# A change to a kernel

A Trainium2 kernel in raw Bass. Each change is traced through the code before it is run; then its result is given, and at the end why.

## The inputs

From the reference program:

~~~python
D_MODEL = 2048
BATCH = 1
SEQ = 256
DEPTH = 1
D_MIX = D_MODEL
SSD_WIDTH = D_MIX // 2
ATT_WIDTH = D_MIX - SSD_WIDTH
SSD_HEAD_DIM = 64
SSD_HEADS = SSD_WIDTH // SSD_HEAD_DIM
SSD_GROUPS = 2
SSD_STATE = 128
SSD_CHUNK = 128
CONV_WIDTH = 4
CONV_CH = SSD_WIDTH + 2 * SSD_GROUPS * SSD_STATE
ATT_HEAD_DIM = 64
ATT_HEADS = ATT_WIDTH // ATT_HEAD_DIM
ATT_KV_HEADS = 4
ATT_GROUP = ATT_HEADS // ATT_KV_HEADS
KV_WIDTH = ATT_KV_HEADS * ATT_HEAD_DIM
CMP_BLOCK = 32
CMP_STRIDE = 16
CMP_HIDDEN = 256
SEL_BLOCK = 64
N_SELECT = 16
WINDOW = 512
Q_BLOCK = 128
N_BRANCH = 3
ROPE_THETA = 500000.0
ROPE_DIM = ATT_HEAD_DIM // 4
D_FF = -((-8 * D_MODEL) // (3 * 256)) * 256
NORM_EPS = 1e-6
NEG_INF = -1e30
FORCE_SCORE = 1e4
IN_WIDTHS = (SSD_WIDTH, CONV_CH, SSD_HEADS, ATT_WIDTH, KV_WIDTH, KV_WIDTH, KV_WIDTH, KV_WIDTH, KV_WIDTH, KV_WIDTH, ATT_HEADS * N_BRANCH)
D_IN = sum(IN_WIDTHS)
A_HEAD_DIM = 128
A_WIDTH = D_MODEL // 2
A_HEADS = A_WIDTH // A_HEAD_DIM
A_CHUNK = 64
def setup_inputs(seed=0):
    out = dict(first_inputs(seed))
    for name, value in second_inputs(seed + 1).items():
        if name != "x":
            out[name + "_2"] = value
    return out
def setup_inputs(seed=0):
    import zlib
    import numpy as np
    out = dict(_drawn_inputs(seed))
    spreads = {}
    factors = {'conv_b': 3.892,
     'cmp_pe_k': 8.0,
     'b_fox_f_2': 6.386,
     'hgrn_norm_w_2': 6.011,
     'norm_mix_post_2': 3.464,
     'norm_ffn_pre_2': 3.327,
     'norm_ffn_post_2': 4.973}
    for name, (base, spread) in spreads.items():
        noise = np.random.default_rng([zlib.crc32(name.encode()), seed]).standard_normal(out[name].shape)
        drawn = base * np.exp(spread * noise) if base else spread * noise
        out[name] = jnp.asarray(drawn.astype(out[name].dtype))
    for name, factor in factors.items():
        out[name] = (out[name] * factor).astype(out[name].dtype)
    return out
~~~

## The kernel

This version passes the check below. Parts that the changes do not touch are left out, as marked.

~~~python
import numpy as np
import concourse.bass as bass
from concourse import mybir
from contextlib import ExitStack
P = 128
D = 2048
T = 256
KT = D // P
CH = 512
FF = 5632
NCH = FF // CH
GROUPS = [(0, 4), (4, 8), (8, 11)]
NRAW = 5
NSPL = 4
# ... lines 15 to 29 left out
class Engine:
    def __init__(self, sem):
        self.sem, self.n, self.queue, self.seen = sem, 0, [], {}
    def do(self, fn, inc=True):
        self.n += inc
        self.queue.append((fn, inc))
        return (self.sem, self.n)
    def wait(self, *marks):
        for m in marks:
            if m is not None and self.seen.get(m[0].name, 0) < m[1]:
                self.seen[m[0].name] = m[1]
                self.queue.append((m, None))
    def last(self):
        return (self.sem, self.n) if self.n else None
    def play(self, eng):
        for fn, inc in self.queue:
# ... lines 46 to 51 left out
def build(nc, ins, out, tap=None):
# ... lines 53 to 58 left out
    MUL, ADD, SUB, MAX, MIN = ALU.mult, ALU.add, ALU.subtract, ALU.max, ALU.min
    ctx = ExitStack()
    with ctx:
# ... lines 62 to 66 left out
        whi = sb("whi", [P, NSPL, 1024], R)
        wlo = sb("wlo", [P, NSPL, 1024], R)
# ... lines 69 to 71 left out
        scr = sb("scr", [P, 2, D])
# ... lines 73 to 76 left out
        WN = (nc.sbuf_bytes_remaining // 4 - 64) // 2 * 2
# ... lines 78 to 82 left out
        def C(name, rows=P):
            o, w = OFF[name]
            return cst[0:rows, o:o + w]
        V = Engine(sem("s_dve"))
        A = Engine(sem("s_act"))
        E = Engine(sem("s_pe"))
        S = Engine(sem("s_sp"))
# ... lines 90 to 93 left out
        s_out = sem("s_out")
# ... lines 95 to 117 left out
        def act(o, i, f=ACT.Copy, w=(), own=True, **kw):
            A.wait(*w)
            if own:
                A.wait(A.last())
            return A.do(lambda e: e.activation(o, i, f, **kw))
        def tt(o, a, b, op, w=(), own=True):
            V.wait(*w)
            if own:
                V.wait(V.last())
            return V.do(lambda e: e.tensor_tensor(o, a, b, op))
# ... lines 128 to 144 left out
        def tp(o, i, inc=False, w=()):
            E.wait(*w)
            k = i.shape[0]
            return E.do(lambda e: e.transpose(o, i, C("ident")[0:k, 0:k]), inc)
# ... lines 149 to 166 left out
        def item(name, src, kind, ks, ncols, opnd="x", rawonly=False):
            items.append(dict(name=name, src=src, kind=kind, ks=ks, nc=ncols, op=opnd, raw=rawonly))
        def kpairs(a, b):
            return [[k, k + 1] for k in range(a, b, 2)]
        w_in1, w_n1, cmp1, w_outd, gu1, dn1 = (ins[n] for n in ("w_in1", "w_n1", "cmp1", "w_out1", "gu1", "dn1"))
        names = ["k", "q0", "q1", "v", "c", "x0", "x1", "x2", "z0", "z1"]
        kinds = dict(k="feat", q="feat", v="tok", c="feat", x="feat", z="tok")
        for n, nm in enumerate(names):
            item("1" + nm, w_in1[n], kinds[nm[0]], kpairs(0, KT), CH)
            if nm == "v":
                item("1g", w_n1, "thin", [list(range(KT))], 64)
            if nm == "x0":
                item("1mk", cmp1[0], "cmp", [list(range(4 * u, 4 * u + 4)) for u in range(4)], 256, rawonly=True)
                item("1mv", cmp1[1], "cmp", [list(range(4 * u, 4 * u + 4)) for u in range(4)], 256, rawonly=True)
        for c in range(4):
            item(f"1oa{c}", w_outd[c][4:8], "tok", kpairs(0, 8), CH, "h")
        for c in range(4):
            item(f"1os{c}", w_outd[c][0:4], "tok", kpairs(8, 16), CH, "h")
        def ffn_items(b, gu, dn):
            for g, (c0, c1) in enumerate(GROUPS):
                for c in range(c0, c1):
                    item(f"{b}fg{c}", gu[0][c], "tok", kpairs(0, KT), CH)
                    item(f"{b}fu{c}", gu[1][c], "tok", kpairs(0, KT), CH)
                for c in range(4):
                    item(f"{b}fd{g}_{c}", dn[c][2 * c0:2 * c1], "tok", kpairs(0, 4 * (c1 - c0)), CH, "h")
        ffn_items(1, gu1, dn1)
        w_in2 = ins["w_in2"]
        names = (["af0", "af1", "aq0", "aq1", "ai0", "ai1", "ag0", "ag1", "bq0", "bq1", "bk0", "bk1", "bv0", "bv1"]
                 + [f"ga{c}" for c in range(4)] + [f"gb{c}" for c in range(4)])
        for n, nm in enumerate(names):
            item("2" + nm, w_in2[n], "feat" if nm[:2] in ("af", "aq", "bq", "bk") else "tok", kpairs(0, KT), CH)
            if nm == "bv1":
                item("2bf", ins["w_n2"], "thin", [list(range(KT))], 8)
        for c in range(4):
            item(f"2ua{c}", ins["w_up"][0][c], "tok", kpairs(0, 8), CH)
        for c in range(4):
            item(f"2ub{c}", ins["w_up"][1][c], "tok", kpairs(8, 16), CH)
        for c in range(4):
            item(f"2o{c}", ins["w_o"][c], "tok", kpairs(0, KT), CH, "h")
        ffn_items(2, ins["gu2"], ins["dn2"])
        units = []
        for it in items:
# ... lines 209 to 215 stand in the diff
                if j >= NRAW:
                    old = units[j - NRAW]
                    if "freed" not in old:
                        return
                    S.wait(*old["freed"])
                u = units[j]
                slot = j % NRAW
                S.queue.append((lambda e, u=u, slot=slot: e.dma_start(raw[:, slot, 0:u["n"]], u["src"]).then_inc(s_raw[slot], 16), False))
                u["landed"] = (s_raw[slot], 16 * (j // NRAW + 1))
                state["dma"] += 1
        split_free = [None] * NSPL
        def pump_split(upto):
            while state["split"] <= min(upto, len(units) - 1):
                j = state["split"]
                state["split"] += 1
                u = units[j]
# ... lines 232 to 239 stand in the diff
                lo = tt(wlo[:, s, 0:n], raw[:, r, 0:n], whi[:, s, 0:n].bitcast(F), SUB, w=(hi, split_free[s]), own=False)
                u["hi"], u["lo"] = hi, lo
                split_free[s] = None
                u["freed"] = (hi, lo)
                pump_dma()
        pair_free = [[], []]
        opnd_ready = {"x": [None] * KT, "h": [None] * KT}
        opnds = {"x": (xhi, xlo), "h": (hhi, hlo)}
        later = []
        def due(n):
            for t in [t for t in later if t[0] <= n]:
                later.remove(t)
                t[1]()
        pe_units = [0]
        pair_at = [0]
        held = []
        def run_item(it, evac, defer=False):
            pair = pair_at[0] % 2
            pair_at[0] += 1
            banks = [ps[:, 2 * pair, :], ps[:, 2 * pair + 1, :]]
            hi_t, lo_t = opnds[it["op"]]
            nU = len(it["ks"])
            ncol = it["nc"]
            for ui in range(nU):
                gi = it["first"] + ui
                u = units[gi]
                pump_split(gi + NSPL - 1)
                pump_dma()
                if ui == 0:
                    E.wait(*pair_free[pair])
                if it["raw"]:
                    E.wait(u["landed"])
                    w4 = raw[:, gi % NRAW, 0:u["n"]].rearrange("p (k n) -> p k n", n=ncol)
                    kv = 0 if it["name"] == "1mk" else 1
                    for kk, k in enumerate(u["ks"]):
                        last = mm(banks[0][0:60, 0:256], flat[:, kv, k, :], w4[:, kk, :], start=(k == 0), stop=(k == 15),
                                  inc=(kk == len(u["ks"]) - 1), w=flat_ready if kk == 0 else ())
# ... lines 277 to 332 left out
        def flush():
            for t in list(later):
                later.remove(t)
                t[1]()
# ... lines 337 to 347 left out
        ones = C("OS")[:, 0:128]
        class Row:
            def __init__(self, width, chunks):
                self.width, self.parts, self.rs, self.m = width, small(2, chunks), small(2), None
            def add(self, tb, c, src, w):
                self.m = act(junk[:, 0:src.shape[1]], src, ACT.Square, accum_out=self.parts[:, tb, c:c + 1], w=w)
            def finish(self):
                p, r = self.parts, self.rs
                m = self.m
                if p.shape[2] > 1:
                    m = vdo(lambda e: e.reduce_sum(r, p, AX), w=(m,))
                else:
                    m = vcopy(r, p[:, :, 0], w=(m,))
                m = ts(r, r, 1.0 / self.width, EPS, MUL, ADD, w=(m,))
                m = act(r, r, ACT.Sqrt, w=(m,))
                self.m = vdo(lambda e: e.reciprocal(r, r), w=(m,))
                return self.m
        def warm(src, w=()):
            act(junk[:, 1:2], src, ACT.Sqrt, w=w)
        RB2 = RB[:, :].unsqueeze(1).to_broadcast([P, 2, T])
        def spread(rs, w):
# ... lines 369 to 373 left out
            for tb in range(2):
                m = mm(pb[:, tb * 128:tb * 128 + 128], rsq[:, tb, :], C("ident"), inc=(tb == 1), w=(m,))
# ... lines 376 to 379 left out
        def evac_split(dst, k, pb, m, wcols, prior):
            hi_t, lo_t = opnds[dst]
            A.wait(*prior)
            V.wait(*prior)
            if wcols is None:
# ... lines 385 to 387 left out
            else:
                for j in range(2):
                    hi = act(hi_t[:, k + j, :], pb[:, j * 256:j * 256 + 256], w=(m,), scale=wcols(k + j), own=False)
                for j in range(2):
                    lo = stt(lo_t[:, k + j, :], pb[:, j * 256:j * 256 + 256], wcols(k + j), hi_t[:, k + j, :].bitcast(F), MUL, SUB, w=(hi,))
            opnd_ready[dst][k] = opnd_ready[dst][k + 1] = (hi, lo)
            return (hi, lo)
        def tiles_T(dst, k, col, marks, wcols=None, prior=(), src=scr):
            b = B.get()
            pb = B.ap(b)
            for j in range(2):
                for tb in range(2):
                    m = tp(pb[:, j * 256 + tb * 128:j * 256 + tb * 128 + 128], src[:, tb, col + j * 128:col + j * 128 + 128],
                           inc=(j == 1 and tb == 1), w=marks)
            ms = evac_split(dst, k, pb, m, wcols, prior)
            B.put(b, *ms)
            return m
        G = W_(8192, 2, CH)
        Hb = W_(8192 + 1024, 2, CH)
        bcw = W_(WN - 512 - 2048, D)
        bc_n = [0]
        def load_bcw(i, marks):
            def go():
                S.wait(*marks)
                S.queue.append((lambda e: e.dma_start(bcw, ins["wb"][i]).then_inc(s_bc, 16), False))
# ... lines 413 to 416 left out
        def ffn(b, acc_first, row, done, side=None, before=()):
            dst = h if b == 1 else scr
            def ev_gate(it, banks, last):
                ms = []
                for tb in range(2):
                    ms.append(act(G[:, tb, :], banks[tb], ACT.Silu, w=(last, fst.get("g_free"), row.m) + tuple(before), scale=row.rs[:, tb:tb + 1]))
                fst["g"] = ms[-1]
                return ms
            def ev_up(it, banks, last):
# ... lines 426 to 431 left out
                def transposes():
                    for j in range(0, 4, 2):
                        fst["h_free"] = tiles_T("h", 4 * (c - g0) + j, j * 128, (ms[-1],), prior=(fst.get("down"),), src=Hb)
                later.append((pe_units[0] + 2, transposes))
                return ms
            def ev_down(it, banks, last):
                c = int(it["name"].split("_")[1])
# ... lines 439 to 466 left out
        hid = W_(15232, 2, 2, 60)
# ... lines 468 to 474 left out
        hidT = W_(19536, 2, 256)
# ... lines 476 to 489 left out
        R1 = {}
# ... lines 491 to 528 left out
        def rope(src, dst, ntile, ready):
            pend = None
            for t in list(range(0, ntile, 2)) + [None]:
                if pend is not None:
                    b, m, p = pend
                    rv = RT[:, 0:512].rearrange("p (a b) -> p a b", a=2)
                    tt(dst[:, p:p + 2, :], src[:, p:p + 2, :], bc(C("cos"), 1, [P, 2, T]), MUL, w=ready)
                    m = tt(rv, B.ap(b).rearrange("p (a b) -> p a b", a=2), bc(C("sin"), 1, [P, 2, T]), MUL, w=(m,), own=False)
                    B.put(b, m)
                    R1["rope"] = tt(dst[:, p:p + 2, :], dst[:, p:p + 2, :], rv, ADD)
                if t is not None:
                    b = B.get()
                    m = mm(B.ap(b), C("perm"), src[:, t:t + 2, :].rearrange("p a b -> p (a b)"), inc=True, w=ready)
                    pend = (b, m, t)
                yield
        def attend(tasks):
# ... lines 545 to 550 left out
            for i in range(n + 5):
# ... lines 552 to 565 left out
                if 1 <= i < n + 1:
# ... lines 567 to 569 left out
                    mk = C("cm")[:, 256 - Kn:256]
                    V.wait(t["sm"], sx_free[j % 2])
                    for r in range(t["nh"]):
                        t["sx"] = V.do(lambda e, r=r, pb=pb, mn=mn, mk=mk, Kn=Kn, sc=t["scale"], sx=sx: e.tensor_tensor_reduce(
                            out=sx[:, r * Kn:r * Kn + Kn], in0=pb[:, r * Kn:r * Kn + Kn], in1=mk, scale=-sc, scalar=3e38,
# ... lines 575 to 603 left out
        def att_o(tb, hh):
            return scr[:, tb, 1024 + hh * 512:1024 + hh * 512 + 512].rearrange("p (h d) -> p h d", h=8)
        def attention1():
            E.wait(R1["rope"], R1["1v"])
            tasks = []
            def task(tb, hh, br, g, r0, nh, first, lastt):
# ... lines 610 to 612 left out
                    for r in range(nh):
                        m = mm(pb[:, r * Kn:r * Kn + Kn], qr[p0:p0 + 64, (g // 2) * 4 + r0 + r, tb * 128:tb * 128 + 128],
                               kr[p0:p0 + 64, br * 2 + g // 2, 0:Kn], inc=(r == nh - 1))
                    return m
                def values(po, pt):
                    for r in range(nh):
                        for kb in range(nb):
                            q = r * nb + kb
                            c = (4 * (g % 2) + r0 + r) * 64
                            m = mm(po[:, c:c + 64], pt[:, q * 128:q * 128 + 128], vt[:, kb, br * 256 + g * 64:br * 256 + g * 64 + 64],
                                   start=(kb == 0), stop=(kb == nb - 1), inc=(r == nh - 1 and kb == nb - 1))
                    return m
                t = dict(Kn=Kn, nh=nh, scale=0.125, scores=scores, values=values, new=first)
                if lastt:
                    n0 = len(tasks) + 1 - 8 // nh
                    def fin(po, pv, pm):
                        w8 = wgt[:, 0:8].rearrange("p (a b) -> p a b", b=nh)
                        z8 = zsum[:, n0:n0 + 8 // nh, 0:nh]
                        vdo(lambda e: e.reciprocal(w8, z8), w=(pm, R1["1g"]))
                        gv = gs[:, tb, :].rearrange("p (h b) -> p h b", b=3)[:, 8 * hh:8 * hh + 8, br + 1]
                        tt(wgt[:, 0:8], wgt[:, 0:8], gv, MUL)
                        o = att_o(tb, hh)
                        pv_ = po.rearrange("p (h d) -> p h d", h=8)
                        if br == 0:
                            tt(o, pv_, bc(wgt[:, 0:8], 2, [P, 8, 64]), MUL, w=(pv,))
                        else:
                            rt = RT[:, 0:512].rearrange("p (h d) -> p h d", h=8)
                            m = tt(rt, pv_, bc(wgt[:, 0:8], 2, [P, 8, 64]), MUL, w=(pv,))
                            tt(o, o, rt, ADD)
                    t["fin"] = fin
                tasks.append(t)
            for tb in range(2):
                nh = 4 if tb == 0 else 2
                for hh in range(2):
                    for br in range(2):
                        part = [(g, r0) for g in (2 * hh, 2 * hh + 1) for r0 in range(0, 4, nh)]
                        for x, (g, r0) in enumerate(part):
                            task(tb, hh, br, g, r0, nh, x == 0, x == len(part) - 1)
# ... lines 651 to 657 stand in the diff
            w2v = C("w2v").rearrange("p (a b) -> p a b", a=2)
            for ht in range(2):
                m = mm(pb[:, 0:60], w2k[:, ht, :], hid[:, 0, ht, :], start=(ht == 0), stop=(ht == 1), inc=(ht == 1), w=hs)
            a = act(kcT, pb[:, 0:60], w=(m,))
            B.put(b, a)
            for ht in range(2):
                vcopy(hrep[:, ht, :].rearrange("p (g r i) -> p g r i", g=4, r=4),
                      hid[:, 1, ht, :].rearrange("p (g i) -> p g i", g=4).unsqueeze(2).to_broadcast([P, 4, 4, 15]), w=hs)
            mh = V.last()
            for gp in range(2):
                b = B.get()
                pb = B.ap(b)
                for ht in range(2):
                    m = mm(pb[0:120, 0:64], hrep[:, ht, gp * 120:gp * 120 + 120], w2v[:, ht, :],
                           start=(ht == 0), stop=(ht == 1), inc=(ht == 1), w=(mh,))
                m = tt(BD[0:120, gp, :].rearrange("p (c d) -> p c d", c=8), bc(pb[0:120, 0:64], 1, [120, 8, 64]),
                       bc(C("bd", 120), 2, [120, 8, 64]), MUL, w=(m,))
                B.put(b, m)
            mbd = m
            mt = E.last()
            yield
            for tb in range(2):
                bs = [B.get(), B.get()]
                for par in range(2):
                    for g2 in range(2):
                        for r in range(4):
                            p0, g = par * 64, 2 * g2 + par
                            m = mm(B.ap(bs[par])[:, (4 * g2 + r) * 15:(4 * g2 + r) * 15 + 15], qf[p0:p0 + 64, g2 * 4 + r, tb * 128:tb * 128 + 128],
                                   kcT[p0:p0 + 64, g * 15:g * 15 + 15], inc=(g2 == 1 and r == 3), w=(a,))
                yield
                s = SX[:, 0:240].rearrange("p (h i) -> p h i", i=15)
                s4 = SX[:, 0:240].rearrange("p (a b c) -> p a b c", a=2, b=2)
                e = PMs[0][:, 0:240].rearrange("p (h i) -> p h i", i=15)
                cadd = C("cadd")[:, tb * 15:tb * 15 + 15]
                cmul = C("cmul")[:, tb * 15:tb * 15 + 15]
                for par in range(2):
                    ml = act(s4[:, :, par, :], B.ap(bs[par])[:, 0:120].rearrange("p (a c) -> p a c", a=2), w=(m,), scale=0.125)
                    B.put(bs[par], ml)
# ... lines 696 to 702 left out
                m = vdo(lambda e_: e_.reciprocal(t16a, t16a))
                gv = gs[:, tb, :].rearrange("p (h b) -> p h b", b=3)[:, :, 0]
                mw = tt(t16a, t16a, gv, MUL, w=(m, R1["1g"]))
                m = tt(e, e, bc(cmul, 1, [P, 16, 15]), MUL, w=(m,))
                yield
                b = B.get()
                pb = B.ap(b)
                for gp in range(2):
                    mt = tp(pb[0:120, gp * 128:gp * 128 + 128], PMs[0][:, gp * 120:gp * 120 + 120], inc=(gp == 1), w=(m,))
                m = act(PTs[0][0:120, 0:256], pb[0:120, 0:256], w=(mt,))
                B.put(b, m)
                yield
                for gp in range(2):
                    b = B.get()
                    pb = B.ap(b)
                    mo = mm(pb, PTs[0][0:120, gp * 128:gp * 128 + 128], BD[0:120, gp, :], inc=True, w=(m, mbd))
                    rt = RT[:, 0:512].rearrange("p (h d) -> p h d", h=8)
                    m2 = tt(rt, pb.rearrange("p (h d) -> p h d", h=8), bc(t16a[:, 8 * gp:8 * gp + 8], 2, [P, 8, 64]), MUL, w=(mo, mw))
                    B.put(b, m2)
                    tt(att_o(tb, gp), att_o(tb, gp), rt, ADD, w=(m2,))
                yield
        def flatten():
            pes = [C("pek"), C("pev")]
            for kv in range(2):
                for par in range(2):
                    p0 = par * 64
                    for jp in range(2):
                        for q in range(2):
                            for hq in range(2):
                                src = ckv[p0:p0 + 64, kv * 2 + hq, :].rearrange("p (i j) -> p i j", j=16)
                                c0 = (2 * hq + par) * 15
                                o = flat[jp * 64:jp * 64 + 64, kv, 8 * q:8 * q + 8, c0:c0 + 15]
                                i_ = src[:, q:q + 15, jp:16:2].rearrange("p i j -> p j i")
                                pe = pes[kv][p0:p0 + 64, 16 * q + jp:16 * q + 16:2].unsqueeze(2).to_broadcast([64, 8, 15])
                                m = tt(o, i_, pe, ADD, w=(R1["1c"],), own=False)
                    if kv == 1 and par == 1:
                        flat_ready.append(m)
# ... lines 740 to 746 stand in the diff
                for ht in range(2):
                    mt = tp(pb[:, ht * 60:ht * 60 + 60], hidT[0:60, kv, ht * 128:ht * 128 + 128], inc=(ht == 1), w=(m,))
                R1[it["name"]] = a = act(hid[:, kv, :, :], pb[:, 0:120].rearrange("p (a b) -> p a b", a=2), w=(mt,))
                B.put(b, a)
            later.append((pe_units[0] + 2, transposes))
            return [m]
        def ev_v(it, banks, last):
            ms = [act(vt[:, tb, :], banks[tb], w=(last, rowA.m), scale=rowA.rs[:, tb:tb + 1]) for tb in range(2)]
            R1[it["name"]] = ms[-1]
            return ms
        def ev_thin(then):
            def ev(it, banks, last):
                n = it["nc"]
                m = act(thin[0:n, :], banks[0][0:n, 0:T], w=(last,))
                def go():
                    b = B.get()
                    pb = B.ap(b)
                    for tb in range(2):
                        mt = tp(pb[:, tb * 64:tb * 64 + n], thin[0:n, tb * 128:tb * 128 + 128], inc=(tb == 1), w=(m,))
                    B.put(b, *then(it, [pb[:, 0:64], pb[:, 64:128]], mt))
                later.append((pe_units[0] + 2, go))
                return [m]
            return ev
        def ev_g1(it, banks, last):
            ms = []
            for tb in range(2):
                m = act(gs[:, tb, :], banks[tb][:, 16:64], ACT.Sigmoid, w=(last, rowA.m), scale=rowA.rs[:, tb:tb + 1])
            for tb in range(2):
                ms.append(stt(dt[:, tb, :], banks[tb][:, 0:16], rowA.rs[:, tb:tb + 1], C("dtb"), MUL, ADD, w=(m,)))
            d32 = dt.rearrange("p a b -> p (a b)")
            R1["1g"] = V.last()
            def then(m):
                e = act(ec[:, 0:16], C("alog"), ACT.Exp)
                m = ts(ec[:, 0:16], ec[:, 0:16], -1.0, None, MUL, w=(e,))
                R1["dt"] = tt(aa, dt, bc(ec[:, 0:16], 1, [P, 2, 16]), MUL, w=(m,))
            softplus(d32, d32, 32, (V.last(),), False, then)
            return ms
        def ev_conv(it, banks, last):
            n = int(it["name"][-1])
            ms = []
            cw = C("convw")
# ... lines 788 to 791 left out
            def taps(j):
                if j < 4:
                    t = n * 4 + j
                    first[j] = R1["tap0"] = act(xT[:, t, :], CT[:, j, :], ACT.Identity, scale=cw[:, t * 4 + 3:t * 4 + 4],
                                                bias=C("convb")[:, t:t + 1], w=(ms[1],), own=False)
# ... lines 797 to 806 left out
        def ev_z(it, banks, last):
            n = int(it["name"][-1])
            ms = [act(sz[:, tb, n * 512:n * 512 + 512], banks[tb], ACT.Silu, w=(last, rowA.m), scale=rowA.rs[:, tb:tb + 1]) for tb in range(2)]
# ... lines 810 to 821 left out
        def attention_T():
            R1["attended"] = marks = (V.last(), A.last(), E.last())
            yield
            for k in range(0, 8, 2):
                tiles_T("h", k, 1024 + k * 128, marks, prior=marks)
                yield
        def ssd():
# ... lines 829 to 832 left out
            for t in range(0, 12, 4):
                m = act(xT[:, t:t + 4, :], xT[:, t:t + 4, :], ACT.Silu, w=(R1["taps", 2],), own=False)
# ... lines 835 to 857 left out
            mm(pb[:, 0:16], C("OS")[:, 128:256], aa[:, 0, :], w=(R1["dt"],))
            m = mm(pb[:, 16:32], C("U"), aa[:, 1, :], inc=True)
# ... lines 860 to 885 left out
            mcb = tt(cbm, pb.rearrange("p (a b) -> p a b", a=4), bc(C("U"), 1, [P, 4, 128]), MUL, w=(m,))
            B.put(b, mcb)
            yield
            dsk = bc(C("dsk"), 2, [P, 16, 64])
# ... lines 890 to 895 left out
            mu, seg, me, mk, va, obs, segb = {}, {}, {}, {}, {}, {}, {}
            for i in range(-1, n + 5):
                if 0 <= i - 1 < n:
                    j = i - 1
                    b = segb[j]
                    me[j] = act(EE[:, j % 2, :, :], B.ap(b).rearrange("p (a b) -> p a b", a=4), ACT.Exp, w=(seg[j], mk.get(j - 2)), own=False)
                    B.put(b, me[j])
                if 0 <= i < n:
                    b = B.get()
                    segb[i] = b
                    seg[i] = mm(B.ap(b), C("OS")[:, 128:256], UA[:, i % 2, :, :].rearrange("p a b -> p (a b)"), inc=True, w=(mu[i],))
                if i >= 4 and i - 4 < n and part[i - 4][2] == 1:
# ... lines 908 to 912 left out
                    o = scr[:, c, g * 512:g * 512 + 512]
                    m = tt(o, yv, sz[:, c, g * 512:g * 512 + 512], MUL, w=(m, R1[f"1z{g}"]))
                    rowS.add(c, g, o, (m,))
                    if c == 1:
                        R1["yg", g] = m
                        if g == 1:
                            rowS.finish()
                if 0 <= i - 2 < n:
                    j = i - 2
                    g, c, _ = part[j]
                    mk[j] = tt(MM[:, j % 2, :, :], EE[:, j % 2, :, :], bc(cbm[:, 2 * c + g, :], 1, [P, 4, 128]), MUL,
                               w=(me[j], va.get(j - 2), mcb))
                if i + 1 < n:
                    g, c, hq = part[i + 1]
                    h0 = 8 * g + 4 * hq
                    mu[i + 1] = tt(UA[:, (i + 1) % 2, :, :], bc(C("U"), 1, [P, 4, 128]), bc(aa[:, c, h0:h0 + 4], 2, [P, 4, 128]), MUL,
                                   w=(seg.get(i - 1),))
                if 0 <= i - 3 < n:
# ... lines 931 to 934 left out
                    for r in range(4):
                        hd = 8 * g + 4 * hq + r
                        va[j] = mm(B.ap(obs[g, c])[:, (4 * hq + r) * 64:(4 * hq + r) * 64 + 64], MM[:, j % 2, r, :],
                                       xd[:, c, hd * 64:hd * 64 + 64], inc=(r == 3), w=(mk[j], mx))
                if i in (8, 12):
                    g = i == 12
                    for k in range(4 * g, 4 * g + 4, 2):
                        tiles_T("h", 8 + k, k * 128, (R1["yg", g],), wcols=lambda kk: C("snw")[:, kk - 8:kk - 7], prior=(R1["yg", g],))
# ... lines 943 to 950 left out
        DD = W_(S0 + 9728, 4, T)
# ... lines 952 to 956 left out
        def lower_bounds():
            l0, l1 = C("lb0"), C("lb1")
# ... lines 959 to 1012 left out
        gsil = scr[:, :, 1024:2048]
        def hgrn():
            E.wait(R1["2ai1"])
            for hg in range(2):
# ... lines 1017 to 1036 left out
                for li, m_ in enumerate(seq):
# ... lines 1038 to 1058 left out
                    elif m_ == 0:
                        for c in range(2):
                            B.put(bs[c], tt(AM[:, 4 * c:4 * c + 4, :], B.ap(bs[c]).rearrange("p (a b) -> p a b", a=4),
                                            bc(C("lev")[:, 0:128], 1, [P, 4, 128]), MUL, w=(m, am_free)))
                    else:
                        lix = 1 + LEVELS.index(m_)
                        mask = C("lev")[:, lix * 128:lix * 128 + 128].bitcast(I32)
# ... lines 1066 to 1087 left out
                for c in range(2):
                    pb = B.ap(bs[c])
                    pv = pb.rearrange("p (h d) -> p h d", h=4)
                    sq = DD.rearrange("p a b -> p (a b)")[:, 512 * c:512 * c + 512].rearrange("p (h d) -> p h d", h=4)
                    t4 = t16a[:, 4 * c:4 * c + 4]
                    a = act(sq, pv, ACT.Square, w=(m, V.last()))
                    vdo(lambda e, t4=t4, sq=sq: e.reduce_sum(t4, sq, AX), w=(a,))
# ... lines 1095 to 1097 left out
                    o = scr[:, c, h0 * 128:h0 * 128 + 512].rearrange("p (h d) -> p h d", h=4)
# ... lines 1099 to 1101 left out
            for c in range(2):
                R1["oa"] = tt(scr[:, c, 0:1024], scr[:, c, 0:1024], gsil[:, c, :], MUL, w=(R1["2ag1"],))
# ... lines 1104 to 1110 left out
        def ev_bf(it, banks, last):
            ms = []
            for tb in range(2):
                ms.append(stt(lf[:, tb, :], banks[tb][:, 0:8], rsB[:, tb:tb + 1], C("bfox"), MUL, ADD, w=(last, R1["rsB"])))
# ... lines 1115 to 1118 left out
        def fox():
# ... lines 1120 to 1127 left out
            def task(tb, h0, nh, first, lastt):
# ... lines 1129 to 1133 left out
                def prep(free):
                    m = tt(L0, bc(C("U"), 1, [P, nh, 128]), bc(lf[:, tb, h0:h0 + nh], 2, [P, nh, 128]), MUL, w=(free, R1["2bf"]))
# ... lines 1136 to 1138 left out
                def scores(pb):
                    for r in range(nh):
                        o = pb[:, r * Kn:r * Kn + Kn]
                        mm(o, bq[:, h0 + r, tb * 128:tb * 128 + 128], bk[:, h0 + r, 0:Kn], start=True, stop=False)
                        if tb:
                            mm(o[:, 0:128], LU[:, 1, r, :], C("OS")[:, 128:256], start=False, stop=False, w=lu)
                        m = mm(o, LU[:, 0, r, :], C("OS")[:, 256 - Kn:256], start=False, stop=True, inc=(r == nh - 1), w=lu)
# ... lines 1146 to 1154 left out
                t = dict(Kn=Kn, nh=nh, scale=1.0, prep=prep, scores=scores, values=values, new=first)
                if lastt:
                    n0, hq = len(tasks) + 1 - 4 // nh, h0 // 4
                    def fin(po, pv, pm):
# ... lines 1159 to 1161 left out
                        o = scr[:, tb, 1024 + hq * 512:1024 + hq * 512 + 512].rearrange("p (h d) -> p h d", h=4)
# ... lines 1163 to 1175 left out
                s_ = W[:, n * 1024 + tb * 512:n * 1024 + tb * 512 + 512]
                ms.append(tt(s_, s_, banks[tb], MUL, w=(last, R1[f"2ga{n}"])))
            return ms
        def ev_ub(it, banks, last):
            n = int(it["name"][-1])
            ms = []
            for tb in range(2):
                sa = W[:, n * 1024 + tb * 512:n * 1024 + tb * 512 + 512]
                s_ = W[:, 4096 + n * 1024 + tb * 512:4096 + n * 1024 + tb * 512 + 512]
                o = scr[:, tb, n * 512:n * 512 + 512]
                m = tt(s_, s_, banks[tb], MUL, w=(last, R1[f"2gb{n}"]))
                ms.append(m)
                R1[f"mg{n}"] = tt(o, s_, sa, ADD, w=(m, R1["o_T"]))
            def transposes():
                for j in range(0, 4, 2):
                    tiles_T("h", 4 * n + j, n * 512 + j * 128, (R1[f"mg{n}"],), prior=(R1[f"mg{n}"],))
            later.append((pe_units[0] + 2, transposes))
            return ms
        def ev_acc(dst, add, row=None):
            def ev(it, banks, last):
                n = int(it["name"][-1])
                ms = []
                for tb in range(2):
                    o = dst[:, tb, n * 512:n * 512 + 512]
                    ms.append(tt(o, o, banks[tb], ADD, w=(last,)) if add else act(o, banks[tb], w=(last,)))
                    if row is not None:
                        row.add(tb, n, o, (ms[-1],))
                R1["acc"] = ms[-1]
                if add:
                    V.wait(ms[-1])
                return ms
            return ev
        def ev_os(it, banks, last):
            n = int(it["name"][-1])
            ms = []
            for tb in range(2):
                o = h[:, tb, n * 512:n * 512 + 512]
                ms.append(stt(o, banks[tb], rowS.rs[:, tb:tb + 1], o, MUL, ADD, w=(last, rowS.m)))
# ... lines 1214 to 1225 stand in the diff
                later.append((pe_units[0] + delay, go))
            else:
                go()
        rowA, rowS, rowF, rowX, rowY, rowP, rowZ = Row(D, 4), Row(1024, 2), Row(D, 4), Row(D, 4), Row(D, 4), Row(D, 4), Row(D, 4)
        rowG = Row(D, 4)
        fwn = small(16)
        xt = scr[:, :, :].rearrange("p a b -> p (a b)").rearrange("p (k t) -> p k t", k=KT)
        n_c = [0]
        def load(sem_, o, i):
            n_c[0] += 1
            S.queue.append((lambda e: e.dma_start(o, i).then_inc(sem_, 16), False))
        pieces = [(0, 2), (2, 4), (4, 8), (8, 12), (12, 16)]
        s_xt = [sem(f"s_xt{i}") for i in range(5)]
        def load_xt(i):
            a, z = pieces[i]
            load(s_xt[i], xt[:, a:z, :], ins["xT"][:, a:z, :])
        vdo(lambda e: e.memset(junk[:, 0:1], 1.0))
        warm(junk[:, 0:1], (V.last(),))
        load(s_c, cst[:, 0:NPAR], ins["cst"][:, 0:NPAR])
        load_xt(0)
        pump_dma(1)
        load_xt(1)
        pump_dma(2)
        load_xt(2)
        pump_dma(4)
        load_xt(3)
        pump_dma(5)
        load_xt(4)
        A.wait((s_c, 16))
        V.wait((s_c, 16))
        def x_tiles(q):
            for k in range(*pieces[q]):
                w = C("anw")[:, k:k + 1]
                hi = act(xhi[:, k, :], xt[:, k, :], w=((s_xt[q], 16),), scale=w, own=False)
                lo = stt(xlo[:, k, :], xt[:, k, :], w, xhi[:, k, :].bitcast(F), MUL, SUB, w=(hi, (s_xt[q], 16)), own=False)
                opnd_ready["x"][k] = (hi, lo)
        def start_side():
            yield
            x_tiles(2)
            yield
            x_tiles(3)
            yield
            for tb in range(2):
                load(s_x, h[:, tb, :], ins["x"][tb])
            x_tiles(4)
            yield
            load(s_k, cst[:, NPAR:], ins["cst"][:, NPAR:])
            for _ in range(5):
                yield
            for tb in range(2):
                for c in range(4):
                    rowA.add(tb, c, h[:, tb, c * 512:c * 512 + 512], ((s_x, 32),))
                yield
            rowA.finish()
            yield
            E.wait((s_k, 16))
            V.wait((s_k, 16))
            A.wait((s_k, 16))
# ... lines 1284 to 1289 stand in the diff
        run(["1k"], ev_feat(kraw, None), side, defer=True)
        run(["1q0"], ev_feat(qf, None), side)
        for _ in side:
            pass
        assert not held
        run(["1q1"], ev_feat(qf, None), rope(kraw, kr, 4, (R1["1k"],)))
        run(["1v"], ev_v, rope(qf, qr, 8, (R1["1q1"],)))
        run(["1g"], ev_thin(ev_g1))
        att = attention1()
        run(["1c"], ev_feat(ckv, None), att)
        side = both(att, flatten())
        run(["1x0"], ev_conv, side)
        run(["1mk", "1mv"], ev_cmp, att)
        def second():
            yield from att
            yield from compressed()
            yield from attention_T()
            yield from ssd()
        side = second()
        run(["1x1", "1x2"], ev_conv, side)
        run(["1z0", "1z1"], ev_z, side)
        while opnd_ready["h"][7] is None:
            next(side)
        run([f"1oa{c}" for c in range(4)], ev_acc(h, True), side)
        before = (V.last(), A.last(), E.last())
        run([f"1os{c}" for c in range(4)], ev_os)
        mb = load_bcw(0, before)
        def done1(c, m):
            chunk_T(c, m, rowX, fwn)
        A.wait(tt(fwn, C("fnl"), C("nmp"), MUL))
        ffn(1, True, rowF, done1, before=before)
        lower_bounds()
        def x2():
            yield
            V.wait(mb)
            free = E.last()
            before = ()
            for tb in range(2):
                for c in range(4):
                    if before:
                        rowZ.add(*before)
                    o = h[:, tb, c * 512:c * 512 + 512]
                    m = stt(o, o, rowX.rs[:, tb:tb + 1], bcw[:, c * 512:c * 512 + 512], MUL, MUL, w=(rowX.m, free))
                    before = (tb, c, o, (m,))
                    yield
            rowZ.add(*before)
            yield
            m = rowZ.finish()
# ... lines 1338 to 1342 left out
            S.wait(m)
            S.queue.append((lambda e: e.dma_start(keep, h[:, :, :].rearrange("p a b -> p (a b)")).then_inc(s_keep, 16), False))
        keep = nc.dram_tensor("keep", (P, 2 * D), F, kind="Internal").ap()
        ones256 = C("OS")[:, 0:1].to_broadcast([P, T])
# ... lines 1347 to 1355 left out
        run(["2ag0", "2ag1"], ev_t1024(gsil, ACT.Silu), side)
        run(["2bq0", "2bq1"], ev_feat(bq, None, 128.0 ** -0.5), side)
        run(["2bk0", "2bk1"], ev_feat(bk, None), side)
        run(["2bv0", "2bv1"], ev_t1024(bv_), side)
        run(["2bf"], ev_thin(ev_bf), side)
        side = chain(side, fox())
        run([f"2ga{c}" for c in range(4)], ev_ga(0), side)
        run([f"2gb{c}" for c in range(4)], ev_ga(1), side)
        xdone = E.last()
        m = V.last()
        for k in range(0, 8, 2):
            tiles_T("x", k, k * 128, (R1["oa"],), wcols=lambda kk: C("hnw"), prior=(xdone,))
        for k in range(8, 16, 2):
            R1["o_T"] = tiles_T("x", k, k * 128, (R1["fox"],), prior=(xdone,))
        S.wait(R1["o_T"])
        S.queue.append((lambda e: e.dma_start(h[:, :, :].rearrange("p a b -> p (a b)"), keep).then_inc(s_keep, 16), False))
        mb = load_bcw(1, [V.last(), A.last(), E.last()])
        run([f"2ua{c}" for c in range(4)], ev_ua)
        run([f"2ub{c}" for c in range(4)], ev_ub)
        before = (V.last(), A.last(), E.last())
        def ev_o(it, banks, last):
            c = int(it["name"][-1])
            ms = []
            for tb in range(2):
                rowY.add(tb, c, banks[tb], (last,))
            sq = rowY.m
            if c == 3:
                V.wait((s_keep, 32))
                rowY.finish()
                for tb in range(2):
                    R1["post0"] = post(0, rowY, tb)
            for tb in range(2):
                ms.append(tt(scr[:, tb, c * 512:c * 512 + 512], banks[tb], bcw[:, c * 512:c * 512 + 512], MUL, w=(sq, mb)))
            return ms
        def post(c, row, tb):
            y, o = scr[:, tb, c * 512:c * 512 + 512], h[:, tb, c * 512:c * 512 + 512]
            return stt(o, y, row.rs[:, tb:tb + 1], o, MUL, ADD, w=(row.m,), own=False)
        run(["2o0", "2o1"], ev_o)
        warm(ones[:, 0:1])
        run(["2o2", "2o3"], ev_o)
# ... lines 1396 to 1425 stand in the diff
            @block.sync
            def _(e):
                S.play(e)
            @block.scalar
            def _(e):
                A.play(e)
            @block.vector
            def _(e):
                V.play(e)
            @block.tensor
            def _(e):
                E.play(e)
def constants():
    f = np.float32
    j = np.arange(128)
    c0 = OFF["ident"][0]
    c = np.zeros((128, NCST - c0), f)
    def put(name, a):
        o, w = OFF[name]
        c[:a.shape[0], o - c0:o - c0 + w] = a.reshape(a.shape[0], -1)
    put("ident", np.eye(128, dtype=f))
    put("U", (j[:, None] <= j[None, :]).astype(f))
    SU = (j[:, None] > j[None, :]).astype(f)
    put("OS", np.concatenate([np.ones((128, 128), f), SU], 1))
    d = j % 64
    perm = np.zeros((128, 128), f)
    for m in range(128):
        if d[m] < 8:
            perm[m + 8, m] = 1
        elif d[m] < 16:
            perm[m - 8, m] = 1
    put("perm", perm)
    put("cm", np.concatenate([np.zeros((128, 128), f), np.where(j[None, :] > j[:, None], f(NEG), f(0))], 1))
    lev = np.zeros((8, 128, 128), f)
    lev[0] = np.eye(128)
    for i, m in enumerate(LEVELS):
        s, t = j[:, None], j[None, :]
        lev[1 + i] = (s // (2 * m) == t // (2 * m)) & (s % (2 * m) < m) & (t % (2 * m) >= m)
# ... lines 1464 to 1491 left out
def kernel(**inputs):
# ... lines 1493 to 1496 left out
    z, xbc, dtr, q, kc, vc, ks, vs, kw, vw, gate = np.split(w, np.cumsum([1024, 1536, 16, 1024] + [256] * 6), axis=1)
# ... lines 1498 to 1501 left out
    aq, af, ai, ag, bq, bk, bv, bf, ga, gb = np.split(w2, np.cumsum([1024] * 7 + [8, 2048]), axis=1)
# ... lines 1503 to 1508 left out
        cols.append(np.concatenate([pe, pe], axis=0))
# ... lines 1510 to 1543 left out
~~~

## The check

Each version is built for the chip and then run in the instruction-level simulator with its race detector on. The run must end, and the outputs must be finite and agree with the reference within bounds. A version can fail by a data race, a semaphore race, a deadlock, NaN or inf, wrong values, a read of memory that it has not written, or a refusal by the build. The simulator fills memory that was never written with NaN and refuses most reads of bytes that still belong to an earlier tile.

## Change 1, to the kernel above

~~~diff
--- before.py
+++ after.py
@@ -209,7 +209,7 @@
             it["first"] = len(units)
             for u, ks in enumerate(it["ks"]):
                 units.append(dict(item=it, u=u, ks=ks, src=it["src"][u], n=len(ks) * it["nc"]))
-        state = dict(dma=0, split=0, nraw={})
+        state = dict(dma=0, split=0, cut=0)
         def pump_dma(upto=10 ** 9):
             while state["dma"] < min(len(units), upto):
                 j = state["dma"]
@@ -232,8 +232,8 @@
                 if u["item"]["raw"]:
                     continue
                 pump_dma()
-                s = state["nraw"].setdefault("n", 0) % NSPL
-                state["nraw"]["n"] += 1
+                s = state["cut"] % NSPL
+                state["cut"] += 1
                 u["slot"] = s
                 n, r = u["n"], j % NRAW
                 hi = act(whi[:, s, 0:n], raw[:, r, 0:n], w=(u["landed"], split_free[s]), own=False)
@@ -651,7 +651,8 @@
             yield from attend(tasks)
         def compressed():
             V.wait(A.last())
-            hs = [R1["1mk"], R1["1mv"]]
+            hs = [act(hid, hid, ACT.Silu, w=(R1["1mk"], R1["1mv"]))]
+            yield
             b = B.get()
             pb = B.ap(b)
             w2k = C("w2k").rearrange("p (a b) -> p a b", a=2)
@@ -740,7 +741,7 @@
                     yield
         def ev_cmp(it, banks, last):
             kv = 0 if it["name"] == "1mk" else 1
-            m = act(hidT[0:60, kv, :], banks[0][0:60, 0:256], ACT.Silu, w=(last,))
+            m = act(hidT[0:60, kv, :], banks[0][0:60, 0:256], w=(last,))
             def transposes():
                 b = B.get()
                 pb = B.ap(b)
@@ -1214,12 +1215,12 @@
             chunk_T(n, ms[-1], rowF, "fnw")
             return ms
         def chunk_T(n, m, row, wname, src=h, delay=1, prior=None):
+            wcol = C(wname) if isinstance(wname, str) else wname
             def go():
+                for j in range(0, 4, 2):
+                    tiles_T("x", 4 * n + j, n * 512 + j * 128, (m,), wcols=lambda k: wcol[:, k:k + 1], prior=(prior or m,), src=src)
                 for tb in range(2):
                     row.add(tb, n, src[:, tb, n * 512:n * 512 + 512], (m,))
-                for j in range(0, 4, 2):
-                    tiles_T("x", 4 * n + j, n * 512 + j * 128, (m,), wcols=lambda k: C(wname)[:, k:k + 1] if isinstance(wname, str) else wname[:, k:k + 1],
-                            prior=(prior or m,), src=src)
                 if n == 3:
                     row.finish()
             if delay:
@@ -1284,6 +1285,7 @@
             yield from spread(rowA.rs, (rowA.m,))
             yield
         x_tiles(0)
+        pump_split(0)
         x_tiles(1)
         side = start_side()
         next(side)
@@ -1396,30 +1398,36 @@
         mb2 = load_bcw(2, [V.last()])
         prior = E.last()
         def posts():
+            m = R1["post0"]
             for c in range(4):
-                if c == 0:
-                    m = R1["post0"]
-                else:
-                    post(c, rowY, 0)
-                    m = post(c, rowY, 1)
                 chunk_T(c, m, rowP, "nfp", delay=0, prior=prior)
+                if c < 3:
+                    post(c + 1, rowY, 0)
+                    m = post(c + 1, rowY, 1)
                 yield
                 if c:
                     yield
         def done2(c, m):
             for tb in range(2):
+                rowG.add(tb, c, scr[:, tb, c * 512:c * 512 + 512], (m,))
+            sq = rowG.m
+            if c == 3:
+                rowG.finish()
+                for q in range(3):
+                    send(q)
+            for tb in range(2):
                 y = scr[:, tb, c * 512:c * 512 + 512]
-                rowG.add(tb, c, y, (m,))
-                m = tt(y, y, bcw[:, c * 512:c * 512 + 512], MUL, w=(rowG.m, mb2))
+                tt(y, y, bcw[:, c * 512:c * 512 + 512], MUL, w=(sq, mb2))
+            if c == 3:
+                V.wait(V.last())
+                send(3)
+        def send(c):
+            for tb in range(2):
+                S.wait(post(c, rowG, tb))
+                S.queue.append((lambda e, tb=tb: e.dma_start(out[tb][:, c * 512:c * 512 + 512], h[:, tb, c * 512:c * 512 + 512]).then_inc(s_out, 16), False))
         side = posts()
         next(side)
         ffn(2, False, rowP, done2, side=side, before=before)
-        flush()
-        rowG.finish()
-        for c in range(4):
-            for tb in range(2):
-                S.wait(post(c, rowG, tb))
-                S.queue.append((lambda e, tb=tb, c=c: e.dma_start(out[tb][:, c * 512:c * 512 + 512], h[:, tb, c * 512:c * 512 + 512]).then_inc(s_out, 16), False))
         S.wait((s_out, 16 * 8))
         assert item_at[0] == len(items) and state["dma"] == len(units)
         with nc.Block() as block:
~~~

### Trace

1. The diff, hunk by hunk.
- `state`: the nested counter `nraw["n"]` becomes `state["cut"]`; it picks slot `s` of `whi`/`wlo`.
- `pump_split`: the same renaming, `% NSPL`.
- `compressed`: a new in-place ScalarE `Silu` over all of `hid`, then a new `yield` before `B.get()`.
- `ev_cmp`: the evacuation into `hidT` becomes a plain Copy.
- `chunk_T`: `wcol` is hoisted; `tiles_T` now precedes `row.add`.
- Start: `pump_split(0)` between `x_tiles(0)` and `x_tiles(1)`; touches `raw` slot 0, `whi`/`wlo` slot 0, `s_raw`.
- `posts`: `post(c + 1, ...)` moves behind `chunk_T(c, ...)`; touches `h`, `scr`.
- `done2` and new `send`: `rowG.finish()`, the final posts and the output DMAs on `s_out` move inside `done2(3)`; the trailing `flush()` and the tail loop are removed.

2. The counter. Both forms start at 0 and rise by one per split unit: slots 0, 1, 2, 3, 0. Nothing differs.

3. The moved Silu, values. Silu is elementwise and the transpose `hidT` to `hid` only permutes elements, so Silu after the transpose gives the same numbers. `hid` is `[P, 2, 2, 60]`. The writer `act(hid[:, kv, :, :], pb[:, 0:120]...)` covers 128 partitions, both `ht` and 60 columns for each `kv`, so all 240 columns are written once both closures have run. The operand is SBUF in and SBUF out with identical patterns, three free dims, on ScalarE.

4. Are `R1["1mk"]` and `R1["1mv"]` set when the Silu is traced? The old line read the same two keys at the same point, the first step of `compressed`, so the lookup happens no earlier than before. The Silu waits on both marks and, with `own=True`, on `A.last()`. Readers: the `w2k` matmuls carry `w=hs`, and the `vcopy` into `hrep` carries `w=hs`; `hs` is now the Silu's mark. Both read after the in-place write.

5. The new `yield` shifts the later steps of `compressed` and those of `attention_T` by one unit. `V.wait(A.last())` stays ahead of it. Can a `ev_conv` write fall into the gap and hit `hid` or `hidT`? Their offsets are 15232 and 19536; the layout of the neighbours is left out. `compressed` already spans many yields beside `1x1`/`1x2`, and `hid` is last read one step later than before. `while opnd_ready["h"][7] is None: next(side)` keeps `1oa` from starting before the tiles of `attention_T` are traced, whatever the shift. Whether `ssd` is drained before `1os` reads tiles 8 to 15 is decided in `run`, which is left out; `ev_os` needs `rowS.m`, and `run(1oa..., side)` is the last call given that generator.

6. `chunk_T` reorder. `tiles_T` reads `src` on TensorE with `w=marks=(m,)`; `row.add` reads it on ScalarE with `w=(m,)`. Both only read `src`. `row.add` writes `junk` and `parts` under `own=True`. `row.finish()` at `n == 3` still follows the last `row.add`. In `evac_split`, `A.wait(*prior)` and `V.wait(*prior)` are unchanged. `wcol[:, k:k + 1]` is the same column as before. A later overwrite of `h` that waits on `rowX.m` is covered: `finish` waits on `self.m`, the last Square, which waited on `A.last()`. The marks such as `free = E.last()` cover the transposes, which were issued in the same `go()` call as before.

7. `pump_split(0)` early. `upto=0` handles j = 0 only: unit `1k`, n = 2 × 512 = 1024, r = 0, s = 0. `pump_dma(1)` already queued it, so `u["landed"] = (s_raw[0], 16)` exists; `hi` waits on it and `lo` waits on `hi`. `split_free[0]` is None. Inside, `pump_dma()` finds `state["dma"] == 5`; j = 5 needs `units[0]["freed"]`. The first call returns; the second, after `freed` is set, queues `S.wait(hi, lo)` and the DMA of unit 5, then returns at j = 6. Could that wait block a load that ScalarE needs first? All five `load_xt` and the `s_c` load precede it on the sync queue. On ScalarE `hi` follows `x_tiles(0)`, which needs `s_c` and `s_xt[0]`; on VectorE `lo` follows the `lo` of tiles 0 and 1. None depends on a later sync entry, so no cycle forms. The loads of `h` and `s_k` come later and merely queue behind it. `run_item` then calls `pump_split(3)` and continues from j = 1.

8. `posts`, by hand. Step 1 (`next(side)`): `chunk_T(0, post0)`, then posts of chunk 1, yield. Step 2: `chunk_T(1)`, posts of 2, two yields. Then `chunk_T(2)`, posts of 3; then `chunk_T(3)` with `rowP.finish()`. Yield count is 1+2+2+2 = 7 as before, and each `chunk_T(c)` falls on the same step as before, so `opnd_ready["x"]` timing is kept.

9. Are the earlier posts ordered? `post(1, rowY, 0)` has `own=False` and reads `scr` chunk 1, written by VectorE in `ev_o(1)`; it waits on `rowY.m`, the reciprocal issued in `ev_o(3)` behind own-waits that cover earlier VectorE work. Chunk 2's write in `ev_o(2)` also precedes that `finish`. Chunk 3 is different: its `tt` writes come after `finish` in `ev_o(3)`. The Trainium skill, "VectorE: DVE Perf Modes", warns that a same-engine read-after-write needs a semaphore. The cover is `stt(lo_t..., w=(hi,))` in `evac_split`, called without `own=False`: `chunk_T(0)` issues it before any moved post, and it waits on `V.last()`, which includes both chunk-3 writes. `post(3)` comes later still. `m` is the tb = 1 post on the same counting semaphore as tb = 0, the mark handed to `chunk_T` as before. Posts write `h` chunk c+1 while TensorE and ScalarE read chunk c: disjoint columns.

10. `done2` for c = 0 to 2. Both Squares read `scr` chunk c after `m`; `sq` is the second, which waited on the first; both in-place multiplies wait on `sq` and `mb2`.

11. `done2(3)`. `sq` is captured before `finish` overwrites `rowG.m`. `finish` waits on the last Square, reduces, and sets `rowG.m` to the reciprocal. `send(0..2)`: six posts wait on that reciprocal, whose own-waits cover the multiplies of chunks 0 to 2. The chunk-3 multiplies wait on `sq`. Then `V.wait(V.last())` orders `post(3, ...)`, `own=False`, behind both multiplies. Each DMA waits on its post; `c` is the parameter of `send`, so each lambda keeps its own value. Increments: 4 × 2 × 16 = 128, equal to `S.wait((s_out, 16 * 8))`. The sync wait depends only on VectorE work already queued; any weight DMA was issued before the last item ran.

12. The removed `flush()`. If `done2(3)` or a task sat in `later`, it would be dropped. The lines of `ev_down` and the end of `ffn` that call `done` are left out. The printed lines show that `ffn(1, ...)`, whose `done1` defers through `later`, is followed by no printed `flush()`, and the last `ev_up` transposes are needed by the down items themselves. `done2` defers nothing.

13. Weighing. No printed line shows an unordered access, a cycle or a changed value. The riskiest new access is `post(3, rowG, tb)` reading `scr` just multiplied on the same engine, closed by `V.wait(V.last())`. The open points are the dropped `flush()` and the one-step shift of the side generator, both decided in unprinted lines. The version is expected to pass.

Verdict before the run: it passes the check (chance of passing: 80 in 100).

### Result

The version passed the check.

## Why change 1 passed

A near version failed with a data race:

~~~text
RaceCondition: Single-core race (core 0)
READ(scr) without proper synchronization with prior op WRITE(scr) which is DVE instruction #1761, but this READ is only synchronized with DVE instructions through #1760.
Prior Instruction I-10591 : DVE TensorTensor wait:S[s_dve]>=1680 out=[dt.float32@scr_set+3584:[[4096, 128], [1, 512]]] in=[dt.float32@scr_set+3584:[[4096, 128], [1, 512]], dt.float32@W_set+21296:[[22320, 128], [1, 512]]] op=AluOpType.mult  update:S[s_dve]++1
[cut]
~~~

From that version to this one:

~~~diff
--- before.py
+++ after.py
@@ -1420,4 +1420,5 @@
                 tt(y, y, bcw[:, c * 512:c * 512 + 512], MUL, w=(sq, mb2))
             if c == 3:
+                V.wait(V.last())
                 send(3)
         def send(c):
~~~

The most exposed place is the tail of `done2` for `c == 3`. There `rowG.finish()` runs before the two in-place multiplies `tt(y, y, bcw[...], MUL, w=(sq, mb2))` of chunk 3. `post` is issued with `own=False` and waits only on `row.m`, the reciprocal from `finish`. That mark covers the multiplies of chunks 0 to 2 through its own-waits, so `send(0)` to `send(2)` are ordered. It does not cover the chunk 3 multiplies, which come later on the same engine. `V.wait(V.last())` before `send(3)` supplies that wait.

The near version lacks only this line. Its message names a DVE multiply, I-10591, writing `scr_set+3584` for 512 columns. With rows of 4096, 3584 = 2048 + 3 × 512, which is `tb = 1`, chunk 3. The reader is synchronized through #1760 but needs #1761; the reading instruction is cut from the message, but the only printed read of those bytes after that multiply is `post(3, rowG, 1)`. The `tb = 0` multiply is already covered, because the `tb = 1` multiply waits on `V.last()` before it runs.

The rule is in the message and in the Trainium skill, "VectorE: DVE Perf Modes": program order does not make a read after a write on VectorE safe, so it needs a wait or an explicit drain; stale data was measured on trn2 between two consecutive VectorE instructions with no semaphore between them. Before the change, `rowG.finish()` came after all multiplies, so `row.m` covered them.

The trace in hindsight. Step 11 decided it: it noted that `sq` is captured before `finish`, that the reciprocal covers chunks 0 to 2, and that `V.wait(V.last())` orders `post(3, ...)` behind both multiplies. Step 13 named that same line as the guard, and the near version's message matches it. Steps 5 and 12 rested on left-out lines (`run`, the layout near `hid`, the caller of `done`), and steps 9 and 11 leaned on `stt` and `vdo` defaulting to an own-wait, and both definitions are left out. The pass settles, for the simulator, that dropping `flush()` loses no needed task and that the extra `yield` in `compressed` does no harm.

To carry over. When a raw Bass change moves a normalising `finish` ahead of some VectorE writes, check each later `own=False` VectorE read: the mark it waits on covers only writes issued before that mark, and later ones need another VectorE wait that covers them, issued before the read, or an explicit drain.
